# A change to a kernel

A Trainium2 kernel in Tile. Each change is traced through the code before it is run; then its result is given, and at the end why.

## The inputs

From the reference program:

~~~python
D_MODEL = 1024
BATCH = 1
SEQ = 512
DEPTH = 2
N_A = DEPTH // 2
N_B = DEPTH - N_A
PLE_DIM = 256
N_HEADS = 16
HEAD_DIM = 64
ROPE_DIM = 32
QK_DIM = HEAD_DIM + ROPE_DIM
Q_LORA = 384
KV_LORA = 256
MIX_WIDTH = N_HEADS * HEAD_DIM
MLA_IN = Q_LORA + KV_LORA + ROPE_DIM + MIX_WIDTH
SB_IN = 2 * MIX_WIDTH
ROPE_THETA = 10000.0
Q_BLOCK = 128
EPS = 1e-6
kernel_name = "yoco_mla_stickbreaking_hybrid"
_drawn_inputs = setup_inputs
def setup_inputs(seed: int = 0) -> dict:
    key = jax.random.key(seed)
    ks = jax.random.split(key, 24)
    def w(k, shape, fan_in):
        return jax.random.normal(k, shape, jnp.float32) * (fan_in ** -0.5)
    def gain(k, shape):
        return 1.0 + 0.02 * jax.random.normal(k, shape, jnp.float32)
    x = jax.random.normal(ks[0], (BATCH, SEQ, D_MODEL), jnp.float32)
    p = jax.random.normal(ks[1], (DEPTH, BATCH, SEQ, PLE_DIM), jnp.float32)
    offs = jax.random.randint(ks[2], (BATCH, 1), 0, 1024, dtype=jnp.int32)
    positions = offs + jnp.arange(SEQ, dtype=jnp.int32)[None, :]
    return {
        "x": x,
        "p": p,
        "positions": positions,
        "mla_ln_g": gain(ks[3], (N_A, D_MODEL)),
        "mla_w_in": w(ks[4], (N_A, D_MODEL, MLA_IN), D_MODEL),
        "mla_q_norm_g": gain(ks[5], (N_A, Q_LORA)),
        "mla_kv_norm_g": gain(ks[6], (N_A, KV_LORA)),
        "mla_w_q_up": w(ks[7], (N_A, Q_LORA, N_HEADS * QK_DIM), Q_LORA),
        "mla_w_kv_up": w(ks[8], (N_A, KV_LORA, N_HEADS * 2 * HEAD_DIM), KV_LORA),
        "mla_q_head_g": gain(ks[9], (N_A, QK_DIM)),
        "mla_k_head_g": gain(ks[10], (N_A, QK_DIM)),
        "mla_w_out": w(ks[11], (N_A, MIX_WIDTH, D_MODEL), MIX_WIDTH),
        "kv_ln_g": gain(ks[12], (D_MODEL,)),
        "w_kv_shared": w(ks[13], (D_MODEL, 2 * MIX_WIDTH), D_MODEL),
        "sb_ln_g": gain(ks[14], (N_B, D_MODEL)),
        "sb_w_in": w(ks[15], (N_B, D_MODEL, SB_IN), D_MODEL),
        "sb_w_out": w(ks[16], (N_B, MIX_WIDTH, D_MODEL), MIX_WIDTH),
        "ple_w_proj": w(ks[17], (DEPTH, PLE_DIM, D_MODEL), PLE_DIM),
        "ple_w_gate": w(ks[18], (DEPTH, D_MODEL, D_MODEL), D_MODEL),
    }
def setup_inputs(seed=0):
    import zlib
    import numpy as np
    out = dict(_drawn_inputs(seed))
    spreads = {}
    factors = {'mla_ln_g': 8.0,
     'mla_q_norm_g': 8.0,
     'mla_kv_norm_g': 8.0,
     'mla_q_head_g': 8.0,
     'mla_k_head_g': 8.0,
     'kv_ln_g': 8.0,
     'sb_ln_g': 8.0}
    for name, (base, spread) in spreads.items():
        noise = np.random.default_rng([zlib.crc32(name.encode()), seed]).standard_normal(out[name].shape)
        drawn = base * np.exp(spread * noise) if base else spread * noise
        out[name] = __import__('jax').numpy.asarray(drawn.astype(out[name].dtype))
    for name, factor in factors.items():
        out[name] = (out[name] * factor).astype(out[name].dtype)
    return out
~~~

## The kernel

This version passes the check below. Parts that the changes do not touch are left out, as marked.

~~~python
from contextlib import contextmanager
import concourse.bass as bass
from concourse import mybir
from concourse.masks import make_identity
F32 = mybir.dt.float32
F32R = mybir.dt.float32r
BF16 = mybir.dt.bfloat16
I32 = mybir.dt.int32
AF = mybir.ActivationFunctionType
ALU = mybir.AluOpType
AX = mybir.AxisListType
PSUM = bass.MemoryType.PSUM
DRAM = bass.MemoryType.DRAM
P = 128
S = 512
D = 1024
NK = D // P
NT = S // P
NH = 16
HD = 64
RD = 32
QK = HD + RD
QL = 384
KL = 256
GH = 4
NG = NH // GH
EPS = 1e-6
NEG = -1.0e30
NCOL = 29
C_LN, C_QN, C_KVN, C_KVLN, C_SBLN = 0, 8, 11, 13, 21
INV_FREQ = [1.0, 0.5623413324356079, 0.3162277638912201, 0.17782793939113617, 0.10000000149011612,
# ... lines 32 to 34 left out
PTC = 11 * P
WARM = 10
MLA_LEAD = (4, 4, 2)
MLA_PRIO = (50, 50, 50, 50)
MLA_FILL = (0, 100)
SB_PREP = 60
GATES = (4, 1, 1, 2, 0)
HALVES = (0, 0, 2, 6)
EMBEDS = (0, 8, 9)
SPREAD = "gst"
SPREAD_PLE = "gstt"
def _two_pi_parts():
    import math
    rest = 2.0 * math.pi
    parts = []
    for _ in range(2):
        e = math.floor(math.log2(abs(rest)))
        q = 2.0 ** (e - 11)
        c = round(rest / q) * q
        parts.append(c)
        rest -= c
    parts.append(rest)
    return parts
def f32(ap):
    return ap.bitcast(F32)
def trunk_kernel(tc, A):
    from contextlib import ExitStack
    with ExitStack() as ctx:
        Trunk(ctx, tc, A).run()
class Trunk:
    def __init__(self, ctx, tc, A):
        self.tc, self.nc, self.A = tc, tc.nc, A
        self.cp = ctx.enter_context(tc.tile_pool(name="cp", bufs=1))
        self.sp = ctx.enter_context(tc.tile_pool(name="sp", bufs=1))
        self.pp = ctx.enter_context(tc.tile_pool(name="pp", bufs=1, space=PSUM))
        self.dp = ctx.enter_context(tc.tile_pool(name="dp", bufs=1, space=DRAM))
        self.n = 0
        self.lin = False
        self.last_pe = None
    BUFS = {"A": 8, "B": 10, "qk": 8, "hat": 6, "gate": 8, "v": 2, "f": 6, "e": 12, "ws": 3, "wh": 2, "wl": 2, "R": 1,
            "sm": 16, "smg": 3, "g": 2, "s": 2, "t": 3, "o": 1}
    def t(self, shape, dt, tag):
        self.n += 1
        return self.sp.tile(shape, dt, tag=tag, name=f"{tag}{self.n}", bufs=self.BUFS[tag])
    def ps(self, shape, tag):
        self.n += 1
        return self.pp.tile(shape, F32, tag=tag, name=f"{tag}{self.n}", bufs=self.BUFS[tag])
    @contextmanager
    def pri(self, d):
        self.tc.cur_priority += d
        yield
        self.tc.cur_priority -= d
    def gps(self, shape):
        tag = self.cyc[0]
        self.cyc = self.cyc[1:] + tag
        return self.ps(shape, tag)
    def const(self, shape, dt, name):
        return self.cp.tile(shape, dt, tag=name, name=name)
    def pe(self, ins):
        if self.lin:
            if self.last_pe is not None:
                self.tc.add_manual_dep(ins.ins, self.last_pe.name,
                                       mybir.DependencyInfo(mybir.DependencyClass.NoSync, mybir.DependencyReason.DATA),
                                       reason="order")
            self.last_pe = ins.ins
        return ins
    def mm(self, *a, **kw):
        return self.pe(self.nc.tensor.matmul(*a, **kw))
    def tr(self, *a):
        return self.pe(self.nc.tensor.transpose(*a))
    def mm3(self, ps, wh, wl, xh, xl, first, last):
        mm = self.mm
        mm(ps, lhsT=wh, rhs=xh, start=first, stop=False)
        mm(ps, lhsT=wh, rhs=xl, start=False, stop=False)
        mm(ps, lhsT=wl, rhs=xh, start=False, stop=last)
    def split_w(self, src, shape, lo_engine=None):
        nc = self.nc
        lo_engine = lo_engine or self.lo_engine
        wh = self.t(shape, F32R, "wh")
        wl = self.t(shape, F32R, "wl")
        nc.scalar.copy(out=wh, in_=src)
        lo_engine.tensor_tensor(out=wl, in0=src, in1=f32(wh), op=ALU.subtract)
        return wh, wl
    def load_w(self, src, shape):
        ws = self.t(shape, F32, "ws")
        self.nc.sync.dma_start(out=ws, in_=src)
        return ws
    def split_act(self, src, tag, scale=None, lo_engine=None):
        nc = self.nc
        if tag == "A":
# ... lines 125 to 134 left out
        return hi, lo
    def gemm(self, w_dram, acts, evac, first=None):
        for m in range(w_dram.shape[0]):
            self.gemm_chunk(w_dram[m], m, acts, evac, k0=first(m) if first else 0)
    def gemm_chunk(self, *args, **kw):
        for _ in self.gemm_gen(*args, **kw):
            pass
    def gemm_gen(self, w_dram, m, acts, evac, gain=None, k0=0, k1=NK, parts=1, fine=False):
        nc = self.nc
        nk = k1 - k0
        with self.pri(-self.wp):
            ws = self.load_w(w_dram[:, k0:k1], [P, nk, P])
            lo_engine = None
            if gain is not None:
                nc.gpsimd.tensor_tensor(out=ws, in0=ws, in1=gain.unsqueeze(2).to_broadcast((P, nk, P)), op=ALU.mult)
                lo_engine = self.sb_lo
            wh, wl = self.split_w(ws, [P, nk, P], lo_engine)
        w = S // parts
        for i in range(parts):
            cs = slice(i * w, (i + 1) * w)
            ps = self.gps([P, w])
            for k in range(nk):
                xh, xl = acts[k0 + k]
                with self.pri(self.mp):
                    self.mm3(ps, wh[:, k], wl[:, k], xh[:, cs], xl[:, cs], k == 0, k == nk - 1)
                if (fine or k == NK // 2 - 1) and k < nk - 1:
                    yield
            with self.pri(-self.wp):
                evac(m, ps, cs) if parts > 1 else evac(m, ps)
    def row_of(self, col):
        nc = self.nc
        ps = self.ps([P, S], "o")
        for t in range(NT):
            nc.tensor.transpose(ps[:, t * P:(t + 1) * P], col[:, t:t + 1].to_broadcast((P, P)), self.ident)
        r = self.t([P, S], F32, "R")
        nc.scalar.copy(out=r, in_=ps)
        return r
    def setup(self):
        nc, A = self.nc, self.A
        self.maskb = self.const([P, S], BF16, "maskb")
        nc.vector.memset(self.maskb, 0.0)
        idle = self.maskb[:, 0:S - P]
        wps = self.ps([P, S - P], "t")
        nc.scalar.activation(self.const([P, 1], F32, "tbl"), idle[:, 0:1], AF.Square)
        for _ in range(WARM):
            nc.tensor.matmul(wps, lhsT=idle[:, 0:P], rhs=idle, start=True, stop=True)
        self.ident = self.const([P, P], F32, "ident")
        make_identity(nc, self.ident)
        self.ones = self.const([P, P], F32, "ones")
        nc.vector.memset(self.ones, 1.0)
        self.mhalf = self.const([P, 1], F32, "mhalf")
        nc.vector.memset(self.mhalf, -0.5)
        self.mask = self.const([P, S], BF16, "mask")
        nc.gpsimd.memset(self.mask, 0.0)
        nc.gpsimd.affine_select(out=self.mask[:, S - P:S], in_=self.mask[:, S - P:S], pattern=[[-1, P]],
                                compare_op=ALU.is_ge, fill=NEG, base=0, channel_multiplier=1)
        nc.gpsimd.affine_select(out=self.maskb[:, S - P:S], in_=self.maskb[:, S - P:S], pattern=[[-1, P]],
                                compare_op=ALU.not_equal, fill=1.0, base=0, channel_multiplier=1)
        self.maskp = self.const([P, 3 * P], BF16, "maskp")
        nc.vector.memset(self.maskp, 0.0)
        for c in (1, 2):
            d = self.maskp[:, c * P:(c + 1) * P]
            nc.gpsimd.affine_select(out=d, in_=d, pattern=[[-1, P]], compare_op=ALU.not_equal, fill=1.0, base=0,
                                    channel_multiplier=1)
        self.pt = []
        for i in range(2):
            pair = []
            for nm in "hl":
                t = self.const([P, PTC], F32R, f"pt{nm}{i}")
                nc.vector.memset(f32(t[:, 9 * P:10 * P]), 0.0)
                pair.append(t)
            self.pt.append(pair)
    def load_small(self):
        nc, A = self.nc, self.A
        self.hg = self.const([QK, 2], F32, "hg")
        nc.sync.dma_start(out=self.hg, in_=A["head_cols"])
        self.grow = self.const([P, 2 * RD], F32, "grow")
        nc.sync.dma_start(out=self.grow, in_=A["rope_gains"].to_broadcast((P, 2 * RD)))
        self.pos = self.const([P, NT], I32, "pos")
        nc.sync.dma_start(out=self.pos, in_=A["positions"])
    def rope_tables(self):
        nc = self.nc
        v = nc.vector
        H = RD // 2
# ... lines 219 to 256 left out
    def rope(self, out, x, ct, st):
        nc = self.nc
        H = RD // 2
        t1 = self.t(list(x.shape), F32, "f")
        if len(x.shape) == 4:
            ct, st = [a.unsqueeze(2).to_broadcast(x.shape) for a in (ct, st)]
        lo, hi = [(slice(None),) * (len(x.shape) - 1) + (q,) for q in (slice(0, H), slice(H, RD))]
        nc.gpsimd.tensor_tensor(out=t1[lo], in0=x[hi], in1=st[lo], op=ALU.mult)
        nc.gpsimd.tensor_tensor(out=t1[hi], in0=x[lo], in1=st[hi], op=ALU.mult)
        nc.gpsimd.tensor_tensor(out=out, in0=x, in1=ct, op=ALU.mult)
        nc.gpsimd.tensor_tensor(out=out, in0=out, in1=t1, op=ALU.add)
    def mla_in(self):
        nc, A = self.nc, self.A
        gc = self.const([P, NCOL], F32, "gc")
        self.gc = gc
        MC = (QL + KL) // P
        tags = "ggssttt"
        acc = [self.ps([P, S], x) for x in tags[:MC]]
        xacts = []
        sqx = self.t([P, S], F32, "f")
        xss = []
        def square(k):
            if k == 0:
                nc.scalar.activation(sqx, xss[k], AF.Square)
            else:
                sq = self.t([P, S], F32, "f")
                nc.scalar.activation(sq, xss[k], AF.Square)
                nc.gpsimd.tensor_tensor(out=sqx, in0=sqx, in1=sq, op=ALU.add)
# ... lines 285 to 311 left out
        self.xacts = xacts
# ... lines 313 to 323 left out
                nc.scalar.activation(s2, acc[m], AF.Square)
                nc.gpsimd.tensor_tensor(out=sqs[-1], in0=sqs[-1], in1=s2, op=ALU.add)
        self.cq, self.ckv = lats[:QL // P], lats[QL // P:]
        sps = self.ps([P, 3, NT], "o")
        for i, sq in enumerate([sqx] + sqs):
            for t in range(NT):
                nc.tensor.matmul(sps[:, i, t:t + 1], lhsT=sq[:, t * P:(t + 1) * P], rhs=self.ones[:, 0:1],
# ... lines 331 to 335 left out
        vx, vq, vkv, exx, euq, t0, skv2, krc = [w[:, i] for i in range(8)]
# ... lines 337 to 340 left out
        v.tensor_scalar(out=euq, in0=vq, scalar1=EPS, scalar2=None, op0=ALU.mult)
        self.euq = euq
        sx = self.const([P, 2, NT], F32, "sxkv")
        nc.gpsimd.tensor_tensor(out=sx[:, 0], in0=vx, in1=self.mhalf.to_broadcast((P, NT)), op=ALU.pow)
        nc.gpsimd.tensor_tensor(out=sx[:, 1], in0=vkv, in1=self.mhalf.to_broadcast((P, NT)), op=ALU.pow)
        self.sx, self.skv = sx[:, 0], sx[:, 1]
        v.scalar_tensor_tensor(out=skv2, in0=self.skv, scalar=1.0 / QK, in1=self.skv, op0=ALU.mult, op1=ALU.mult)
        self.skv2 = skv2
        self.R1 = self.row_of(self.sx)
# ... lines 350 to 355 left out
    def k_rope(self):
        nc, v = self.nc, self.nc.vector
        t0, krc = self.krw
        ws = self.load_w(self.A["w_r"], [P, NK, RD])
        wr = self.t([P, NK, 2 * RD], F32R, "wh")
        nc.scalar.copy(out=wr[:, :, 0:RD], in_=ws)
        v.tensor_tensor(out=wr[:, :, RD:2 * RD], in0=ws, in1=f32(wr[:, :, 0:RD]), op=ALU.subtract)
        kt = self.ps([2 * RD, S], "t")
        for k in range(NK):
            for i, x in enumerate(self.xacts[k]):
                nc.tensor.matmul(kt, lhsT=wr[:, k], rhs=x, start=(k == 0 and i == 0), stop=(k == NK - 1 and i == 1))
        krt = self.t([2 * RD, S], F32, "f")
        nc.scalar.copy(out=krt, in_=kt)
        kps = self.ps([P, NT, 2 * RD], "t")
        for t in range(NT):
            nc.tensor.transpose(kps[:, t], krt[:, t * P:(t + 1) * P], self.ident[0:2 * RD, 0:2 * RD])
        kr = self.const([P, NT, RD], F32, "kr")
        nc.scalar.copy(out=kr, in_=kps[:, :, RD:2 * RD])
        v.tensor_tensor(out=kr, in0=kps[:, :, 0:RD], in1=kr, op=ALU.add)
        ksq = self.t([P, NT, RD], F32, "f")
        v.tensor_tensor(out=ksq, in0=kr, in1=kr, op=ALU.mult)
        v.tensor_reduce(t0, ksq, axis=AX.X, op=ALU.add)
        v.tensor_tensor(out=krc, in0=self.sx, in1=self.sx, op=ALU.mult)
        v.scalar_tensor_tensor(out=krc, in0=krc, scalar=1.0 / QK, in1=t0, op0=ALU.mult, op1=ALU.mult)
        v.tensor_scalar(out=krc, in0=krc, scalar1=EPS, scalar2=None, op0=ALU.add)
        self.krc = krc
        self.rope_tables()
        self.krot = self.const([P, NT, RD], F32, "krot")
        self.rope(self.krot, kr, *self.tabs[1])
    def gate_raw(self, R, tag):
        def evac(m, ps):
            g = self.t([P, S], F32, tag)
            self.nc.vector.tensor_tensor(out=g, in0=ps, in1=R, op=ALU.mult)
            self.gates[m] = g
        return evac
    def silu(self, m):
        nc = self.nc
        sg = self.t([P, S], F32, "f")
        nc.scalar.activation(sg, self.gates[m], AF.Sigmoid)
        nc.gpsimd.tensor_tensor(out=self.gates[m], in0=self.gates[m], in1=sg, op=ALU.mult)
    def gated(self, m):
        o = self.outs[m]
        e = self.nc.gpsimd if m < NK - 1 else self.nc.vector
        e.tensor_tensor(out=o, in0=o, in1=self.gates[m], op=ALU.mult)
        self.og[m] = self.split_act(o, "A")
    def mla_group(self, g, res):
        nc, A, v = self.nc, self.A, self.nc.vector
# ... lines 403 to 406 left out
        sm = self.t([P, 8, NT * GH], F32, "smg")
        ssq, uq, rq, ssk, uk, rk, fa, fb = [sm[:, i] for i in range(8)]
        for t in range(NT):
            ts = slice(t * P, (t + 1) * P)
            ps = self.gps([P, GH * QK])
            for k in range(3):
                ch, cl = self.cq[k]
                with self.pri(self.mp):
                    self.mm3(ps, ch[:, ts], cl[:, ts], wqh[:, k], wql[:, k], k == 0, k == 2)
            sq = self.t([P, GH, QK], F32, "f")
            nc.scalar.activation(sq, ps, AF.Square)
            for i in range(2):
# ... lines 419 to 422 left out
        b4 = lambda a: a.unsqueeze(2).to_broadcast((P, NT, GH))
        r4 = lambda a: a.rearrange("p (t h) -> p t h", t=NT)
        v.scalar_tensor_tensor(out=r4(uq), in0=r4(ssq), scalar=1.0 / QK, in1=b4(self.euq), op0=ALU.mult, op1=ALU.add)
        nc.gpsimd.tensor_tensor(out=rq, in0=uq, in1=self.mhalf.to_broadcast((P, NT * GH)), op=ALU.pow)
        v.tensor_scalar(out=uq, in0=rq, scalar1=-1.0, scalar2=None, op0=ALU.mult)
        for i, q in enumerate(qn):
            self.rope(q[:, :, :, HD:QK], q[:, :, :, HD:QK], *self.tabs[0])
# ... lines 430 to 434 left out
        V = self.t([P, NT, GH, 2 * HD], F32R, "v")
        for t in range(NT):
            ts = slice(t * P, (t + 1) * P)
            ps = self.gps([P, 2, GH, HD])
            for k in range(2):
                ch, cl = self.ckv[k]
                with self.pri(self.mp):
                    self.mm3(ps, ch[:, ts], cl[:, ts], wkh[:, k], wkl[:, k], k == 0, k == 1)
            sq = self.t([P, GH, HD], F32, "f")
            nc.scalar.activation(sq, ps[:, 0], AF.Square)
            for i in range(2):
# ... lines 446 to 449 left out
                yield
        v.tensor_tensor(out=r4(uk), in0=r4(ssk), in1=b4(self.skv2), op=ALU.mult)
        v.tensor_tensor(out=r4(uk), in0=r4(uk), in1=b4(self.krc), op=ALU.add)
        nc.gpsimd.tensor_tensor(out=rk, in0=uk, in1=self.mhalf.to_broadcast((P, NT * GH)), op=ALU.pow)
        v.tensor_tensor(out=r4(fa), in0=r4(rk), in1=b4(self.skv), op=ALU.mult)
        v.tensor_tensor(out=r4(fb), in0=r4(rk), in1=b4(self.sx), op=ALU.mult)
        eng = v if g < NG - 1 else nc.gpsimd
# ... lines 457 to 463 left out
    def v_evac(self, V, ps, scale):
        nc = self.nc
        hi, lo, src = V[:, :, 0:HD], V[:, :, HD:2 * HD], ps
        nc.scalar.activation(hi, src, AF.Copy, scale=scale)
        nc.vector.scalar_tensor_tensor(out=lo, in0=src, scalar=scale, in1=f32(hi), op0=ALU.mult, op1=ALU.subtract)
    def head_t(self, src, hh, scale):
        nc = self.nc
        ps = self.ps([QK, S], "t")
        for t in range(NT):
            nc.tensor.transpose(ps[:, t * P:(t + 1) * P], src[hh // 2][:, t, hh % 2], self.ident)
        hi = self.t([QK, S], F32R, "qk")
        lo = self.t([QK, S], F32R, "qk")
        if scale is None:
# ... lines 477 to 481 left out
        return hi, lo
    def pt_evac(self, h, u, e, e0=None):
        nc = self.nc
        pt = self.pt[h % 2]
        if u == 0:
            blocks = [(e, c) for c in (2, 0, 1)] if e0 is None else [(e0, 0), (e, 0), (e, 1)]
        else:
            blocks = [(e, c) for c in (1, 0, 2, 3)[:u + 2]]
        ps = self.ps([P, len(blocks), P], "t")
        for i, (src, c) in enumerate(blocks):
            self.tr(ps[:, i], src[:, c * P:(c + 1) * P], self.ident)
        if u == 0:
            views = [x[:, 0:3 * P].rearrange("p (i q) -> p i q", q=P) for x in pt]
        else:
            views = [x[:, 3 * P:PTC].rearrange("p (i q) -> p i q", q=2 * P)[:, 0:u + 2, (u - 1) * P:u * P] for x in pt]
        nc.scalar.copy(out=views[0], in_=ps)
        nc.vector.tensor_tensor(out=views[1], in0=ps, in1=f32(views[0]), op=ALU.subtract)
    def av(self, h, V):
        nc = self.nc
        pt = self.pt[h % 2]
        hh = h % GH
        ps = self.ps([P, S], "o")
        for c in range(NT):
            q0 = (0, 1, 2, 2)[c] * P
            for i, x in enumerate(pt):
                if c == 0:
                    rhs = x[:, 0:10 * P].rearrange("p (i q) -> p i q", q=5 * P)[:, :, 0:2 * P]
                else:
                    rhs = x[:, (2, 7, 9)[c - 1] * P:(5, 9, 11)[c - 1] * P]
                self.mm(ps[:, q0:S], lhsT=V[:, c, hh], rhs=rhs,
                                 start=(c == 0 and i == 0), stop=(c == NT - 1 and i == 1))
        main, rest = (slice(0, HD), slice(HD, P)) if h % 2 == 0 else (slice(HD, P), slice(0, HD))
        if h % 2 == 0:
            self.outs[h // 2] = self.t([P, S], F32, self.out_tag)
        tmp = self.outs[h // 2]
        nc.scalar.copy(out=tmp[main], in_=ps[rest])
        nc.vector.tensor_tensor(out=tmp[main], in0=ps[main], in1=tmp[main], op=ALU.add)
    def mla_prep(self, h, qn, kn, sm, V):
        hh = h % GH
        return self.head_t(qn, hh, self.hs) + self.head_t(kn, hh, None) + (sm, V)
    def mla_front(self, h, j, qh, ql, kh, kl, sm, V):
        nc, v = self.nc, self.nc.vector
        n = (j + 1) * P
        nn = max(n, 2 * P)
        js = slice(j * P, n)
        ps = self.ps([P, S], "s")
        self.mm3(ps[:, 0:nn], qh[:, js], ql[:, js], kh[:, 0:nn], kl[:, 0:nn], True, True)
        e = self.t([P, S], F32, "e")
        st = self.t([P, 4], F32, "sm")
        v.tensor_tensor_reduce(out=e[:, 0:n], in0=ps[:, 0:n], in1=self.mask[:, S - n:S], scale=1.0, scalar=-3.0e38,
                               op0=ALU.add, op1=ALU.max, accum_out=st[:, 0:1])
        i = j * GH + h % GH
        v.tensor_scalar(out=st[:, 1:2], in0=st[:, 0:1], scalar1=sm[:, 1, i:i + 1], scalar2=None, op0=ALU.mult)
        nc.scalar.activation(e[:, 0:n], e[:, 0:n], AF.Exp, bias=st[:, 1:2], scale=sm[:, 2, i:i + 1],
                             accum_out=st[:, 2:3])
        v.reciprocal(out=st[:, 3:4], in_=st[:, 2:3])
        if j >= (2 if h < NH // 2 else 0):
            nc.gpsimd.tensor_scalar(out=e[:, 0:n], in0=e[:, 0:n], scalar1=st[:, 3:4], scalar2=1.0,
                                    op0=ALU.mult, op1=ALU.mult)
        else:
            v.tensor_scalar(out=e[:, 0:n], in0=e[:, 0:n], scalar1=st[:, 3:4], scalar2=None, op0=ALU.mult)
        return e
    def sb_group(self, g, res):
        nc, A, v = self.nc, self.A, self.nc.vector
        ks, qs = {}, {}
        def k_evac(m, ps):
            r = self.t([P, S], F32, "f")
            v.tensor_tensor(out=r, in0=ps, in1=self.R2, op=ALU.mult)
            ks[m] = self.split_act(r, "B")
        def q_evac(m, ps):
            qs[m] = self.split_act(ps, "qk")
        gkv = self.gc[:, C_KVLN:C_KVLN + NK]
        gsb = self.gc[:, C_SBLN:C_SBLN + NK]
        for m in (2 * g, 2 * g + 1):
            yield from self.gemm_gen(A["w_k"][m], m, self.x2, k_evac, gkv, fine=True)
            yield
        for m in (2 * g, 2 * g + 1):
            yield from self.gemm_gen(A["w_sq"][m], m, self.x2, q_evac, gsb, fine=True)
            yield
        V = self.t([P, NT, GH, 2 * HD], F32R, "v")
        res[:] = [qs, ks, V]
        halves = []
# ... lines 564 to 579 left out
    def sb_scores(self, u, qs, ks):
        ps = [self.ps([P, S], "s") for _ in range(2)]
        parts = [(1, 0, 2), (0, 2, 2)] if u == 0 else [(u + 1, 0, u + 2)]
        terms = [(qs[0], ks[0]), (qs[0], ks[1]), (qs[1], ks[0])]
        for j, c0, nb in parts:
            for i, (q, k) in enumerate(terms):
                for hh in range(2):
                    rows = slice(hh * HD, (hh + 1) * HD)
                    self.mm(ps[hh][:, c0 * P:(c0 + nb) * P], lhsT=q[rows, j * P:(j + 1) * P],
                            rhs=k[rows, 0:nb * P], start=i == 0, stop=i == 2, tile_position=(hh * HD, 0))
        return ps
# ... lines 591 to 612 left out
    def sb_layer(self, windows, pair):
        NU = 3
        GS = NU * GH // 2
        N = NU * NH // 2
        bs, ready = {}, None
        for i in range(N + 2):
            n, gen = windows[min(i // GS, len(windows) - 1)]
            turns = GS if i < N else 2
            step = i % GS if i < N else i - N
            quota = n * (step + 1) // turns - n * step // turns
            marks = [quota * x // 6 for x in range(7)]
            def fill(a, z):
                for _ in range(marks[z] - marks[a]):
                    next(gen, None)
            if i < N:
                m, u = divmod(i, NU)
                qs, ks, V = self.groups[i // GS]
                bs[i] = self.sb_front(u, self.sb_scores(u, qs[m], ks[m]))
            fill(0, 1)
            if ready is not None:
                self.av(2 * ready, self.groups[ready // 2][2])
            fill(1, 3)
            b = i - 1
            if 0 <= b < N:
                e = bs.pop(b)
                self.pt_evac(2 * (b // NU), b % NU, e[0])
            fill(3, 4)
            if ready is not None:
                self.av(2 * ready + 1, self.groups[ready // 2][2])
                pair(ready)
                ready = None
            fill(4, 5)
            if 0 <= b < N:
                self.pt_evac(2 * (b // NU) + 1, b % NU, e[1])
                if b % NU == NU - 1:
                    ready = b // NU
            fill(5, 6)
            if i < N and i % GS == GS - 1 or i == N + 1:
                for _ in gen:
                    pass
    def pp_gemm(self, i, halves=(0, 1), early="B", fine=False):
        nc, A = self.nc, self.A
        pacts = []
        ps = self.load_w(A["pT"][i], [P, 2, S])
        for k in range(2):
            pacts.append(self.split_act(ps[:, k], "B"))
        if halves[0] == 0:
            self.ppt = [None] * NK
        for half in halves:
            if half:
                big = self.t([P, NK // 2, S], F32, "v")
            wh, wl = self.split_w(self.load_w(A["w_pp"][i, half], [P, 4, 2, P]), [P, 4, 2, P])
            for mc in range(4):
                ps = self.gps([P, S])
                for k in range(2):
                    xh, xl = pacts[k]
                    self.mm3(ps, wh[:, mc, k], wl[:, mc, k], xh, xl, k == 0, k == 1)
                    if fine and k == 0:
                        yield
                o = self.t([P, S], F32, early) if half == 0 else big[:, mc]
                nc.scalar.copy(out=o, in_=ps)
                self.ppt[half * 4 + mc] = o
                if fine or mc % 2:
                    yield
    def out_half(self, m, w_out, resid, tag):
        nc = self.nc
        def evac(m, ps):
            xs = self.t([P, S], F32, "f")
            nc.sync.dma_start(out=xs, in_=resid[m])
            self.part[m] = self.t([P, S], F32, tag)
            nc.vector.tensor_tensor(out=self.part[m], in0=ps, in1=xs, op=ALU.add)
        self.gemm_chunk(w_out[m], m, self.og, evac, k0=0, k1=NK // 2)
    def out_ple(self, i, w_out, resid, w_gate, finish, last_parts):
        nc, A, v = self.nc, self.A, self.nc.vector
        x1 = [None] * NK
        big = self.t([P, NK // 2, S], F32, "v")
        full = [big[:, m] if m < NK // 2 else self.t([P, S + 8], F32, "e")[:, 0:S] for m in range(NK)]
        def evac(m, ps):
            src = self.part.get(m)
            if src is None:
                src = self.t([P, S], F32, "f")
                nc.sync.dma_start(out=src, in_=resid[m])
            v.tensor_tensor(out=full[m], in0=ps, in1=src, op=ALU.add)
            x1[m] = self.split_act(full[m], ("qk", "gate"))
        self.lo_engine = v
        self.gemm(w_out, self.og, evac, lambda m: NK // 2 if m in self.part else 0)
        def evac2(m, ps, cs=slice(0, S)):
            g = self.t([P, S], F32, "f")[:, cs]
            nc.scalar.activation(g, ps, AF.Sigmoid)
            e = v if m == NK - 1 else nc.gpsimd
            e.tensor_tensor(out=g, in0=g, in1=self.ppt[m][:, cs], op=ALU.mult)
            v.tensor_tensor(out=g, in0=g, in1=full[m][:, cs], op=ALU.add)
            finish(m, g, cs)
        for m in range(NK):
            self.gemm_chunk(w_gate[m], m, x1, evac2, parts=last_parts if m == NK - 1 else 1)
    def layer(self, windows, prep, front, pair, prep_lead, lead, av_lag, off):
        hp = self.tc.high_priority
        heads, es = {}, {}
        NS = NH * NT
        GS = GH * NT
        done = [0] * NG
        for i in range(-prep_lead, NS + lead + av_lag):
            ip = i + prep_lead
            if ip < NS:
                g = ip // GS
                if ip % NT == 0:
                    with hp(offset=off[0]):
                        heads[ip // NT] = prep(ip // NT, *self.groups[g])
                n, gen = windows[g]
                while done[g] * GS < n * (ip % GS + 1):
                    next(gen, None)
                    done[g] += 1
                if ip % GS == GS - 1:
                    for _ in gen:
                        pass
            if 0 <= i < NS:
                with hp(offset=off[1]):
                    es[i] = front(i // NT, i % NT, *heads[i // NT])
            b = i - lead
            if 0 <= b < NS:
                h, j = divmod(b, NT)
                if j > 0:
                    with hp(offset=off[2]):
                        self.pt_evac(h, j - 1, es.pop(b), es.pop(b - 1) if j == 1 else None)
            c = b - av_lag
            if 0 <= c < NS and c % NT == NT - 1:
                h = c // NT
                with hp(offset=off[3]):
                    self.av(h, heads[h][-1])
                if h % 2:
                    pair(h // 2)
    def chain(self, *parts):
        for p in parts:
            if callable(p):
                p()
                yield
            else:
                yield from p
                yield
    def run(self):
        nc, A, v = self.nc, self.A, self.nc.vector
        self.lo_engine = nc.vector
        self.cyc = "g"
        self.wp, self.mp = 0, 0
        self.sb_lo = nc.vector
        self.xres = [A["xT"][m][:, 0:S] for m in range(NK)]
        self.setup()
        self.mla_in()
        self.gates, self.outs, self.og = [[None] * NK for _ in range(3)]
        self.groups = [[] for _ in range(NG)]
        self.out_tag = "f"
        self.part = {}
        def half(m):
            self.out_half(m, A["w_o"][0], self.xres, "gate" if m < NK // 2 else "hat")
        def gate1(m, act):
            yield from self.gemm_gen(A["w_g"][m], m, self.xacts, self.gate_raw(self.R1, "gate"))
            if act:
                self.silu(m)
        def silus():
            for m in range(GATES[0], NK):
                self.silu(m)
        grp = lambda g: self.mla_group(g, self.groups[g])
        self.k_rope()
        self.cyc = SPREAD
        for _ in grp(0):
            pass
        for m in range(GATES[0]):
            for _ in gate1(m, True):
                pass
        windows = []
        self.ppg = self.pp_gemm(0)
        m0 = GATES[0]
        for w in range(NG):
            parts, n = [], 0
            if w + 1 < NG:
                parts.append(grp(w + 1))
                n += 8
            for m in range(m0, m0 + GATES[w + 1]):
                parts.append(gate1(m, False))
                n += 2
            if m0 < NK and m0 + GATES[w + 1] == NK:
                parts.append(silus)
                n += 1
            m0 += GATES[w + 1]
            for m in range(sum(HALVES[:w]), sum(HALVES[:w + 1])):
                parts.append(lambda m=m: half(m))
                n += 1
            if w == NG - 1:
                pg = lambda: next(self.ppg, None)
                for x in EMBEDS:
                    parts.insert(x, pg)
                    n += 1
            windows.append((n, self.chain(*parts)))
        self.cyc = "g"
        self.wp, self.mp = MLA_FILL
        self.lo_engine = nc.gpsimd
        self.layer(windows, self.mla_prep, self.mla_front, self.gated, *MLA_LEAD, MLA_PRIO)
        self.cyc = SPREAD_PLE
        self.wp, self.mp = 0, 0
        for _ in self.ppg:
            pass
        x2d = self.dp.tile([NK, P, S], F32, tag="x2d", name="x2d")
        self.x2 = [None] * NK
        sqx = self.t([P, S], F32, "f")
        def fin0(m, x, cs):
            nc.sync.dma_start(out=x2d[m], in_=x)
            self.x2[m] = self.split_act(x, "A")
            if m == 0:
                nc.scalar.activation(sqx, x, AF.Square)
            else:
                sq = self.t([P, S], F32, "f")
                nc.scalar.activation(sq, x, AF.Square)
                nc.gpsimd.tensor_tensor(out=sqx, in0=sqx, in1=sq, op=ALU.add)
        self.out_ple(0, A["w_o"][0], self.xres, A["w_pg"][0], fin0, 1)
        for _ in self.pp_gemm(1, (0,), "hat"):
            pass
        sps = self.ps([P, NT], "o")
        for t in range(NT):
            nc.tensor.matmul(sps[:, t:t + 1], lhsT=sqx[:, t * P:(t + 1) * P], rhs=self.ones[:, 0:1],
                             start=True, stop=True)
        r2 = self.const([P, NT], F32, "r2")
        v.tensor_scalar(out=r2, in0=sps, scalar1=1.0 / D, scalar2=EPS, op0=ALU.mult, op1=ALU.add)
        nc.gpsimd.tensor_tensor(out=r2, in0=r2, in1=self.mhalf.to_broadcast((P, NT)), op=ALU.pow)
        self.r2 = r2
        self.R2 = self.row_of(r2)
        self.qsc = self.const([P, 2, NT], F32, "qsc")
        for i, x in enumerate((-(HD ** -0.5), HD ** -0.5)):
            v.tensor_scalar(out=self.qsc[:, i], in0=r2, scalar1=x, scalar2=None, op0=ALU.mult)
        self.gates, self.outs, self.og = [[None] * NK for _ in range(3)]
        self.groups = [[] for _ in range(NG)]
        self.out_tag = "gate"
        gsb = self.gc[:, C_SBLN:C_SBLN + NK]
        def gate2(m):
            yield from self.gemm_gen(A["w_sg"][m], m, self.x2, self.gate_raw(self.R2, "f"), gsb, fine=True)
            self.silu(m)
            if m in ready:
                self.gated(m)
        ready = set()
        def pair2(m):
            ready.add(m)
            if self.gates[m] is not None:
                self.gated(m)
        grp = lambda g: self.sb_group(g, self.groups[g])
        self.cyc = SPREAD
        for _ in grp(0):
# ... lines 858 to 860 left out
        windows = [(48, grp(1)),
                   (57, self.chain(gate2(0), grp(2))),
                   (57, self.chain(gate2(1), grp(3))),
                   (48, self.chain(*[gate2(m) for m in range(2, NK)])),
                   (8, self.pp_gemm(1, (1,), fine=True))]
        self.lin, self.wp = True, SB_PREP
        self.sb_layer(windows, pair2)
        self.lin, self.wp = False, 0
        self.cyc = SPREAD_PLE
        def fin1(m, x, cs):
            nc.sync.dma_start(out=A["out"][m][:, cs], in_=x)
        self.out_ple(1, A["w_o"][1], x2d, A["w_pg"][1], fin1, 2)
# ... lines 873 to 876 left out
    def wst(w):
        k, m = w.shape
        return c(w.reshape(k // P, P, m // P, P).transpose(2, 1, 0, 3))
    def cols(g):
        return g.reshape(-1, P).T
# ... lines 882 to 904 left out
def kernel(**inputs):
# ... lines 906 to 911 left out
    A = {}
    for n, a in arrays.items():
        A[n] = nc.dram_tensor(f"in_{n}", a.shape, mybir.dt.from_np(a.dtype), kind="ExternalInput").ap()
    A["out"] = nc.dram_tensor("out", [NK, P, S], F32, kind="ExternalOutput").ap()
# ... lines 916 to 921 left out
~~~

## The check

Each version is built for the chip and then run in the instruction-level simulator with its race detector on. The run must end, and the outputs must be finite and agree with the reference within bounds. A version can fail by a data race, a semaphore race, a deadlock, NaN or inf, wrong values, a read of memory that it has not written, or a refusal by the build. The simulator fills memory that was never written with NaN and refuses most reads of bytes that still belong to an earlier tile. Tile gives a tile its slot at its first write; tiles of one tag take their slots in the order in which the code first writes them, while other ready work may be reordered; a deadlock over slots is found when the kernel is built.

## Change 1, to the kernel above

~~~diff
--- before.py
+++ after.py
@@ -35,14 +35,10 @@
 PTC = 11 * P
 WARM = 10
 MLA_LEAD = (4, 4, 2)
-MLA_PRIO = (50, 50, 50, 50)
-MLA_FILL = (0, 100)
+MLA_PREP = 60
 SB_PREP = 60
-GATES = (4, 1, 1, 2, 0)
-HALVES = (0, 0, 2, 6)
-EMBEDS = (0, 8, 9)
 SPREAD = "gst"
-SPREAD_PLE = "gstt"
+SPREAD_PLE = "gsttt"
 def _two_pi_parts():
     import math
     rest = 2.0 * math.pi
@@ -71,8 +67,8 @@
         self.n = 0
         self.lin = False
         self.last_pe = None
-    BUFS = {"A": 8, "B": 10, "qk": 8, "hat": 6, "gate": 8, "v": 2, "f": 6, "e": 12, "ws": 3, "wh": 2, "wl": 2, "R": 1,
-            "sm": 16, "smg": 3, "g": 2, "s": 2, "t": 3, "o": 1}
+    BUFS = {"A": 8, "B": 10, "qk": 8, "hat": 6, "gate": 8, "v": 2, "f": 6, "e": 8, "ws": 3, "wh": 3, "wl": 3, "R": 1,
+            "sm": 16, "smg": 3, "g": 2, "s": 2, "t": 4}
     def t(self, shape, dt, tag):
         self.n += 1
         return self.sp.tile(shape, dt, tag=tag, name=f"{tag}{self.n}", bufs=self.BUFS[tag])
@@ -139,7 +135,7 @@
     def gemm_chunk(self, *args, **kw):
         for _ in self.gemm_gen(*args, **kw):
             pass
-    def gemm_gen(self, w_dram, m, acts, evac, gain=None, k0=0, k1=NK, parts=1, fine=False):
+    def gemm_gen(self, w_dram, m, acts, evac, gain=None, k0=0, k1=NK, parts=1):
         nc = self.nc
         nk = k1 - k0
         with self.pri(-self.wp):
@@ -155,15 +151,14 @@
             ps = self.gps([P, w])
             for k in range(nk):
                 xh, xl = acts[k0 + k]
-                with self.pri(self.mp):
-                    self.mm3(ps, wh[:, k], wl[:, k], xh[:, cs], xl[:, cs], k == 0, k == nk - 1)
-                if (fine or k == NK // 2 - 1) and k < nk - 1:
+                self.mm3(ps, wh[:, k], wl[:, k], xh[:, cs], xl[:, cs], k == 0, k == nk - 1)
+                if k < nk - 1:
                     yield
             with self.pri(-self.wp):
                 evac(m, ps, cs) if parts > 1 else evac(m, ps)
     def row_of(self, col):
         nc = self.nc
-        ps = self.ps([P, S], "o")
+        ps = self.ps([P, S], "t")
         for t in range(NT):
             nc.tensor.transpose(ps[:, t * P:(t + 1) * P], col[:, t:t + 1].to_broadcast((P, P)), self.ident)
         r = self.t([P, S], F32, "R")
@@ -182,8 +177,6 @@
         make_identity(nc, self.ident)
         self.ones = self.const([P, P], F32, "ones")
         nc.vector.memset(self.ones, 1.0)
-        self.mhalf = self.const([P, 1], F32, "mhalf")
-        nc.vector.memset(self.mhalf, -0.5)
         self.mask = self.const([P, S], BF16, "mask")
         nc.gpsimd.memset(self.mask, 0.0)
         nc.gpsimd.affine_select(out=self.mask[:, S - P:S], in_=self.mask[:, S - P:S], pattern=[[-1, P]],
@@ -324,7 +317,7 @@
                 nc.scalar.activation(s2, acc[m], AF.Square)
                 nc.gpsimd.tensor_tensor(out=sqs[-1], in0=sqs[-1], in1=s2, op=ALU.add)
         self.cq, self.ckv = lats[:QL // P], lats[QL // P:]
-        sps = self.ps([P, 3, NT], "o")
+        sps = self.ps([P, 3, NT], "t")
         for i, sq in enumerate([sqx] + sqs):
             for t in range(NT):
                 nc.tensor.matmul(sps[:, i, t:t + 1], lhsT=sq[:, t * P:(t + 1) * P], rhs=self.ones[:, 0:1],
@@ -341,8 +334,8 @@
         v.tensor_scalar(out=euq, in0=vq, scalar1=EPS, scalar2=None, op0=ALU.mult)
         self.euq = euq
         sx = self.const([P, 2, NT], F32, "sxkv")
-        nc.gpsimd.tensor_tensor(out=sx[:, 0], in0=vx, in1=self.mhalf.to_broadcast((P, NT)), op=ALU.pow)
-        nc.gpsimd.tensor_tensor(out=sx[:, 1], in0=vkv, in1=self.mhalf.to_broadcast((P, NT)), op=ALU.pow)
+        v.tensor_scalar(out=sx[:, 0], in0=vx, scalar1=-0.5, scalar2=None, op0=ALU.pow)
+        v.tensor_scalar(out=sx[:, 1], in0=vkv, scalar1=-0.5, scalar2=None, op0=ALU.pow)
         self.sx, self.skv = sx[:, 0], sx[:, 1]
         v.scalar_tensor_tensor(out=skv2, in0=self.skv, scalar=1.0 / QK, in1=self.skv, op0=ALU.mult, op1=ALU.mult)
         self.skv2 = skv2
@@ -411,8 +404,9 @@
             ps = self.gps([P, GH * QK])
             for k in range(3):
                 ch, cl = self.cq[k]
-                with self.pri(self.mp):
-                    self.mm3(ps, ch[:, ts], cl[:, ts], wqh[:, k], wql[:, k], k == 0, k == 2)
+                self.mm3(ps, ch[:, ts], cl[:, ts], wqh[:, k], wql[:, k], k == 0, k == 2)
+                if k < 2:
+                    yield
             sq = self.t([P, GH, QK], F32, "f")
             nc.scalar.activation(sq, ps, AF.Square)
             for i in range(2):
@@ -423,7 +417,7 @@
         b4 = lambda a: a.unsqueeze(2).to_broadcast((P, NT, GH))
         r4 = lambda a: a.rearrange("p (t h) -> p t h", t=NT)
         v.scalar_tensor_tensor(out=r4(uq), in0=r4(ssq), scalar=1.0 / QK, in1=b4(self.euq), op0=ALU.mult, op1=ALU.add)
-        nc.gpsimd.tensor_tensor(out=rq, in0=uq, in1=self.mhalf.to_broadcast((P, NT * GH)), op=ALU.pow)
+        v.tensor_scalar(out=rq, in0=uq, scalar1=-0.5, scalar2=None, op0=ALU.pow)
         v.tensor_scalar(out=uq, in0=rq, scalar1=-1.0, scalar2=None, op0=ALU.mult)
         for i, q in enumerate(qn):
             self.rope(q[:, :, :, HD:QK], q[:, :, :, HD:QK], *self.tabs[0])
@@ -438,8 +432,9 @@
             ps = self.gps([P, 2, GH, HD])
             for k in range(2):
                 ch, cl = self.ckv[k]
-                with self.pri(self.mp):
-                    self.mm3(ps, ch[:, ts], cl[:, ts], wkh[:, k], wkl[:, k], k == 0, k == 1)
+                self.mm3(ps, ch[:, ts], cl[:, ts], wkh[:, k], wkl[:, k], k == 0, k == 1)
+                if k == 0:
+                    yield
             sq = self.t([P, GH, HD], F32, "f")
             nc.scalar.activation(sq, ps[:, 0], AF.Square)
             for i in range(2):
@@ -450,7 +445,7 @@
                 yield
         v.tensor_tensor(out=r4(uk), in0=r4(ssk), in1=b4(self.skv2), op=ALU.mult)
         v.tensor_tensor(out=r4(uk), in0=r4(uk), in1=b4(self.krc), op=ALU.add)
-        nc.gpsimd.tensor_tensor(out=rk, in0=uk, in1=self.mhalf.to_broadcast((P, NT * GH)), op=ALU.pow)
+        v.tensor_scalar(out=rk, in0=uk, scalar1=-0.5, scalar2=None, op0=ALU.pow)
         v.tensor_tensor(out=r4(fa), in0=r4(rk), in1=b4(self.skv), op=ALU.mult)
         v.tensor_tensor(out=r4(fb), in0=r4(rk), in1=b4(self.sx), op=ALU.mult)
         eng = v if g < NG - 1 else nc.gpsimd
@@ -470,7 +465,7 @@
         nc = self.nc
         ps = self.ps([QK, S], "t")
         for t in range(NT):
-            nc.tensor.transpose(ps[:, t * P:(t + 1) * P], src[hh // 2][:, t, hh % 2], self.ident)
+            self.tr(ps[:, t * P:(t + 1) * P], src[hh // 2][:, t, hh % 2], self.ident)
         hi = self.t([QK, S], F32R, "qk")
         lo = self.t([QK, S], F32R, "qk")
         if scale is None:
@@ -500,7 +495,7 @@
         nc = self.nc
         pt = self.pt[h % 2]
         hh = h % GH
-        ps = self.ps([P, S], "o")
+        ps = self.ps([P, S], "t")
         for c in range(NT):
             q0 = (0, 1, 2, 2)[c] * P
             for i, x in enumerate(pt):
@@ -553,10 +548,10 @@
         gkv = self.gc[:, C_KVLN:C_KVLN + NK]
         gsb = self.gc[:, C_SBLN:C_SBLN + NK]
         for m in (2 * g, 2 * g + 1):
-            yield from self.gemm_gen(A["w_k"][m], m, self.x2, k_evac, gkv, fine=True)
+            yield from self.gemm_gen(A["w_k"][m], m, self.x2, k_evac, gkv)
             yield
         for m in (2 * g, 2 * g + 1):
-            yield from self.gemm_gen(A["w_sq"][m], m, self.x2, q_evac, gsb, fine=True)
+            yield from self.gemm_gen(A["w_sq"][m], m, self.x2, q_evac, gsb)
             yield
         V = self.t([P, NT, GH, 2 * HD], F32R, "v")
         res[:] = [qs, ks, V]
@@ -650,7 +645,7 @@
             if i < N and i % GS == GS - 1 or i == N + 1:
                 for _ in gen:
                     pass
-    def pp_gemm(self, i, halves=(0, 1), early="B", fine=False):
+    def pp_gemm(self, i, halves=(0, 1), early="B"):
         nc, A = self.nc, self.A
         pacts = []
         ps = self.load_w(A["pT"][i], [P, 2, S])
@@ -667,13 +662,12 @@
                 for k in range(2):
                     xh, xl = pacts[k]
                     self.mm3(ps, wh[:, mc, k], wl[:, mc, k], xh, xl, k == 0, k == 1)
-                    if fine and k == 0:
+                    if k == 0:
                         yield
                 o = self.t([P, S], F32, early) if half == 0 else big[:, mc]
                 nc.scalar.copy(out=o, in_=ps)
                 self.ppt[half * 4 + mc] = o
-                if fine or mc % 2:
-                    yield
+                yield
     def out_half(self, m, w_out, resid, tag):
         nc = self.nc
         def evac(m, ps):
@@ -681,7 +675,7 @@
             nc.sync.dma_start(out=xs, in_=resid[m])
             self.part[m] = self.t([P, S], F32, tag)
             nc.vector.tensor_tensor(out=self.part[m], in0=ps, in1=xs, op=ALU.add)
-        self.gemm_chunk(w_out[m], m, self.og, evac, k0=0, k1=NK // 2)
+        yield from self.gemm_gen(w_out[m], m, self.og, evac, k0=0, k1=NK // 2)
     def out_ple(self, i, w_out, resid, w_gate, finish, last_parts):
         nc, A, v = self.nc, self.A, self.nc.vector
         x1 = [None] * NK
@@ -705,55 +699,53 @@
             finish(m, g, cs)
         for m in range(NK):
             self.gemm_chunk(w_gate[m], m, x1, evac2, parts=last_parts if m == NK - 1 else 1)
-    def layer(self, windows, prep, front, pair, prep_lead, lead, av_lag, off):
-        hp = self.tc.high_priority
+    def mla_layer(self, windows, pair):
+        prep_lead, lead, av_lag = MLA_LEAD
         heads, es = {}, {}
         NS = NH * NT
         GS = GH * NT
-        done = [0] * NG
         for i in range(-prep_lead, NS + lead + av_lag):
             ip = i + prep_lead
-            if ip < NS:
-                g = ip // GS
-                if ip % NT == 0:
-                    with hp(offset=off[0]):
-                        heads[ip // NT] = prep(ip // NT, *self.groups[g])
-                n, gen = windows[g]
-                while done[g] * GS < n * (ip % GS + 1):
+            w = min(ip // GS, len(windows) - 1)
+            n, gen = windows[w]
+            turns = GS if w < NG else lead + av_lag
+            step = ip - w * GS
+            quota = n * (step + 1) // turns - n * step // turns
+            marks = [quota * x // 4 for x in range(5)]
+            def fill(a):
+                for _ in range(marks[a + 1] - marks[a]):
                     next(gen, None)
-                    done[g] += 1
-                if ip % GS == GS - 1:
-                    for _ in gen:
-                        pass
+            if ip < NS and ip % NT == 0:
+                heads[ip // NT] = self.mla_prep(ip // NT, *self.groups[ip // GS])
+            fill(0)
             if 0 <= i < NS:
-                with hp(offset=off[1]):
-                    es[i] = front(i // NT, i % NT, *heads[i // NT])
+                es[i] = self.mla_front(i // NT, i % NT, *heads[i // NT])
+            fill(1)
             b = i - lead
             if 0 <= b < NS:
                 h, j = divmod(b, NT)
                 if j > 0:
-                    with hp(offset=off[2]):
-                        self.pt_evac(h, j - 1, es.pop(b), es.pop(b - 1) if j == 1 else None)
+                    self.pt_evac(h, j - 1, es.pop(b), es.pop(b - 1) if j == 1 else None)
+            fill(2)
             c = b - av_lag
             if 0 <= c < NS and c % NT == NT - 1:
                 h = c // NT
-                with hp(offset=off[3]):
-                    self.av(h, heads[h][-1])
+                self.av(h, heads[h][-1])
                 if h % 2:
                     pair(h // 2)
+            fill(3)
+            if w < NG and step == GS - 1 or i == NS + lead + av_lag - 1:
+                for _ in gen:
+                    pass
     def chain(self, *parts):
         for p in parts:
-            if callable(p):
-                p()
-                yield
-            else:
-                yield from p
-                yield
+            yield from p
+            yield
     def run(self):
         nc, A, v = self.nc, self.A, self.nc.vector
         self.lo_engine = nc.vector
         self.cyc = "g"
-        self.wp, self.mp = 0, 0
+        self.wp = 0
         self.sb_lo = nc.vector
         self.xres = [A["xT"][m][:, 0:S] for m in range(NK)]
         self.setup()
@@ -763,54 +755,29 @@
         self.out_tag = "f"
         self.part = {}
         def half(m):
-            self.out_half(m, A["w_o"][0], self.xres, "gate" if m < NK // 2 else "hat")
-        def gate1(m, act):
-            yield from self.gemm_gen(A["w_g"][m], m, self.xacts, self.gate_raw(self.R1, "gate"))
-            if act:
-                self.silu(m)
-        def silus():
-            for m in range(GATES[0], NK):
+            return self.out_half(m, A["w_o"][0], self.xres, "gate" if m < NK // 2 else "hat")
+        def gates(*ms):
+            for m in ms:
+                yield from self.gemm_gen(A["w_g"][m], m, self.xacts, self.gate_raw(self.R1, "gate"))
+                yield
+            for m in ms:
                 self.silu(m)
         grp = lambda g: self.mla_group(g, self.groups[g])
         self.k_rope()
         self.cyc = SPREAD
         for _ in grp(0):
             pass
-        for m in range(GATES[0]):
-            for _ in gate1(m, True):
-                pass
-        windows = []
-        self.ppg = self.pp_gemm(0)
-        m0 = GATES[0]
-        for w in range(NG):
-            parts, n = [], 0
-            if w + 1 < NG:
-                parts.append(grp(w + 1))
-                n += 8
-            for m in range(m0, m0 + GATES[w + 1]):
-                parts.append(gate1(m, False))
-                n += 2
-            if m0 < NK and m0 + GATES[w + 1] == NK:
-                parts.append(silus)
-                n += 1
-            m0 += GATES[w + 1]
-            for m in range(sum(HALVES[:w]), sum(HALVES[:w + 1])):
-                parts.append(lambda m=m: half(m))
-                n += 1
-            if w == NG - 1:
-                pg = lambda: next(self.ppg, None)
-                for x in EMBEDS:
-                    parts.insert(x, pg)
-                    n += 1
-            windows.append((n, self.chain(*parts)))
+        windows = [(45, self.chain(grp(1), gates(0, 1, 2))),
+                   (45, self.chain(grp(2), gates(3, 4, 5))),
+                   (46, self.chain(grp(3), gates(6, 7), half(0), half(1))),
+                   (30, self.chain(*[half(m) for m in range(2, NK)])),
+                   (17, self.pp_gemm(0))]
         self.cyc = "g"
-        self.wp, self.mp = MLA_FILL
+        self.lin, self.wp = True, MLA_PREP
         self.lo_engine = nc.gpsimd
-        self.layer(windows, self.mla_prep, self.mla_front, self.gated, *MLA_LEAD, MLA_PRIO)
+        self.mla_layer(windows, self.gated)
+        self.lin, self.wp = False, 0
         self.cyc = SPREAD_PLE
-        self.wp, self.mp = 0, 0
-        for _ in self.ppg:
-            pass
         x2d = self.dp.tile([NK, P, S], F32, tag="x2d", name="x2d")
         self.x2 = [None] * NK
         sqx = self.t([P, S], F32, "f")
@@ -826,13 +793,13 @@
         self.out_ple(0, A["w_o"][0], self.xres, A["w_pg"][0], fin0, 1)
         for _ in self.pp_gemm(1, (0,), "hat"):
             pass
-        sps = self.ps([P, NT], "o")
+        sps = self.ps([P, NT], "t")
         for t in range(NT):
             nc.tensor.matmul(sps[:, t:t + 1], lhsT=sqx[:, t * P:(t + 1) * P], rhs=self.ones[:, 0:1],
                              start=True, stop=True)
         r2 = self.const([P, NT], F32, "r2")
         v.tensor_scalar(out=r2, in0=sps, scalar1=1.0 / D, scalar2=EPS, op0=ALU.mult, op1=ALU.add)
-        nc.gpsimd.tensor_tensor(out=r2, in0=r2, in1=self.mhalf.to_broadcast((P, NT)), op=ALU.pow)
+        v.tensor_scalar(out=r2, in0=r2, scalar1=-0.5, scalar2=None, op0=ALU.pow)
         self.r2 = r2
         self.R2 = self.row_of(r2)
         self.qsc = self.const([P, 2, NT], F32, "qsc")
@@ -843,7 +810,7 @@
         self.out_tag = "gate"
         gsb = self.gc[:, C_SBLN:C_SBLN + NK]
         def gate2(m):
-            yield from self.gemm_gen(A["w_sg"][m], m, self.x2, self.gate_raw(self.R2, "f"), gsb, fine=True)
+            yield from self.gemm_gen(A["w_sg"][m], m, self.x2, self.gate_raw(self.R2, "f"), gsb)
             self.silu(m)
             if m in ready:
                 self.gated(m)
@@ -862,7 +829,7 @@
                    (57, self.chain(gate2(0), grp(2))),
                    (57, self.chain(gate2(1), grp(3))),
                    (48, self.chain(*[gate2(m) for m in range(2, NK)])),
-                   (8, self.pp_gemm(1, (1,), fine=True))]
+                   (8, self.pp_gemm(1, (1,)))]
         self.lin, self.wp = True, SB_PREP
         self.sb_layer(windows, pair2)
         self.lin, self.wp = False, 0
~~~

### Trace

1. Hunks in order.
- Constants: MLA_PRIO, MLA_FILL, GATES, HALVES and EMBEDS go; `MLA_PREP = 60` appears; SPREAD_PLE becomes "gsttt".
- BUFS: e 12 to 8, wh and wl 2 to 3, t 3 to 4, o removed.
- gemm_gen: loses `fine` and `mp`, and yields after every k but the last.
- row_of, both `sps` and av: PSUM tag "o" becomes "t".
- mhalf goes; the gpsimd `pow` calls become vector `tensor_scalar(... op0=ALU.pow)`.
- mla_group: extra yields inside both k loops.
- head_t: transposes go through `self.tr`.
- sb_group, gate2, pp_gemm: `fine` dropped; pp_gemm yields at k == 0 and after every mc.
- out_half becomes a generator.
- layer becomes mla_layer with quotas; chain takes generators only.
- run: new windows, and `self.lin, self.wp = True, MLA_PREP` around the MLA layer.

2. PSUM space. g 2 + s 2 + t 4 = 8 banks, equal to the old 2 + 2 + 3 + 1. The Trainium skill's PSUM page gives 8 banks of 2 KiB per partition, so the pool fits exactly. Every printed "o" user has moved to "t".

3. SBUF space. e loses 4 × 2080 = 8320 B. wh and wl each gain one slot of about 4.6 KB if the q-up weights are [P, 3, 384]. Growth is under 1 KiB. The total cannot be formed, because split_act and others are partly left out.

4. `pow` on vector. The operands are SBUF fp32 tiles with immediate scalars, and in and out have equal shapes. r2 is in place at the same addresses. No mhalf reader is left in the printed lines. Legal as far as shown.

5. Python-side order in mla_layer. The pair call for m happens at c = 8m+7, so i = 8m+13 and ip = 8m+17. Gates 0-2 are finished by ip 15 and pair(0) is at 17. Gates 3-5 are finished by 31, and pair(3) is at 41. Gates 6 and 7 are finished by 47, and pair(6) is at 65. half(0) reads og[0..3]; og[3] is set at ip 41, and half(0) starts around call 38 of 46, in step 13, ip 45. No None is unpacked.

6. The last window: ip 64..73, w = 4, turns = 6, n = 17. The quotas exhaust the generator by step 5; steps past 5 only call `next` on the exhausted generator, and the drain at i == 69 finds nothing left. This holds.

7. e with 8 slots in the MLA layer. At front i the live tiles are i-4..i, plus i-5 when i-4 has j = 1: six at most. The tiles that `es.pop` takes have their last readers in `pt_evac` in the same turn. Enough. sb_front is left out, so its own demand for e is not judged.

8. qk and hat. A head takes four qk tiles, two heads fit, and prep of head 2 at ip 8 follows head 0's last front at ip 7. On hat, the next group's kn tiles come no earlier than call 13, which is step 4, after prep of head 1 at the start of step 4. Both release orders agree with PE order.

9. Now the new PE order. With `self.lin` True, each `self.mm` and `self.tr` gets a dependency on the previous one, so TensorE instructions are scheduled strictly in code order throughout mla_layer. The kv matmuls, the av matmuls and the head transposes are all in that chain. Question: does any early PE instruction wait for a slot that only a later PE instruction releases?

10. Tag "v" has 2 slots. V0 comes from grp(0) before the layer and V1 from grp(1) in window 0. V2 comes from grp(2), first in window 1: `windows = [..., (45, self.chain(grp(2), gates(3, 4, 5))), ...]`. V2's first write must wait for V0's release.

V0's last reader is av(3), through `self.av(h, heads[h][-1])`: c = 15, b = 17, i = 21, ip = 25, which is step 9 of window 1, between fill(2) and fill(3).

11. When does grp(2) produce its kv chunks? Quotas in window 1 are 45·(step+1)//16: the cumulative count is 11 after step 3, 14 after 4, 16 after 5, 19 after 6, 25 after 8.

The q loop makes two printed yields per t, plus one in the partly left-out lines. One per t matches the author's n: 12 + 7 in grp, 1 from chain, 24 in gates, 1 from chain, total 45. So q takes calls 1-12; kv t = 0 takes 13-14, t = 1 takes 15-16, and t = 2 starts in call 17, in step 6, ip 22. That is three turns before av(3).

12. What does kv t = 2 need? `ps = self.gps([P, 2, GH, HD])` with `self.cyc = "g"` set before the layer, hence tag "g", 2 slots. The t = 0 and t = 1 tiles hold both. Each tile's ps[:, 1] half must be drained into V by v_evac (`nc.scalar.activation(hi, src, AF.Copy, scale=scale)`, then the vector op on the same src). The call itself lies in left-out lines, but its signature takes V and ps, and ps is a per-t local, so t = 0's bank is released only once V2 is written.

13. Closing the ring:
- the kv t = 2 matmul waits for a "g" slot;
- the "g" slot waits for v_evac of kv t = 0;
- v_evac waits for V2's "v" slot;
- that slot waits for av(3), the last reader of V0;
- the av(3) matmuls come after the kv t = 2 matmul on the linear PE chain.
Each edge is either a release or a manual dependency, so no reordering of other engines breaks it.

14. Sensitivity to the unseen yields. Were there two hidden yields per t, t = 2 would start at call 16 + 6 + 1 = 23, in step 8 (cumulative 25), ip 24, still ahead of av(3). With fewer hidden yields it comes earlier still. The old code had no such chain in this layer: `lin` was False there, so av(3) could be scheduled ahead of the kv matmuls.

15. Remaining places. The outs tiles in "f": outs[0..3] wait for "A" slots until gate 7's matmuls, about step 12 of window 2 (ip 44), and outs[4] comes at ip 45. Four of six f slots are held, which leaves two cycling. Tight, but not a cycle. The gate and hat parts of the halves follow releases already issued. In the stick-breaking layer the yields match the old `fine=True` pattern, so its order stays as before.

16. Weighing. No wrong value or unwritten read was found. The slot cycle in window 1 holds on every schedule, because the PE order is fixed by dependencies, and such a cycle is found at build. The forecast is a deadlock over "v" and "g" slots against the linear PE order, at grp(2)'s kv chunk t = 2.

Verdict before the run: it deadlocks (chance of passing: 7 in 100).

### Result

The version deadlocked.

~~~text
DeadlockException: Deadlock detected!
Tile A249_1282 (needed by I-1283, InstTensorCopy from kernel.py::126) is waiting for a slot of tag 'A' of pool 'sp' (bufs=8); all of that tag's slots are held by A10_124, A17_156, A22_184, A28_213, A34_242, A40_271, A46_300, A52_329.
Tile v279_1411 (needed by I-1424, InstActivation from kernel.py::462) is waiting for a slot of tag 'v' of pool 'sp' (bufs=2); all of that tag's slots are held by v101_612, v146_815.
Tile g293_1480 (needed by I-1481, InstMatmult from kernel.py::98) is waiting for a slot of tag 'g' of pool 'pp' (bufs=2); all of that tag's slots are held by g280_1412, g285_1437.
Tile wh348_1745 (needed by I-1747, InstTensorCopy from kernel.py::111) is waiting for a slot of tag 'wh' of pool 'sp' (bufs=3); all of that tag's slots are held by wh275_1405, wh303_1543, wh326_1648.
Tile ws441_2176 (needed by I-2177, InstDMACopy from kernel.py::116) is waiting for a slot of tag 'ws' of pool 'sp' (bufs=3); all of that tag's slots are held by ws347_1743, ws375_1867, ws414_2045.
If the tiles on a line above must be live at the same time, raise bufs= for their tag or give some of them another tag.
  line 883, in kernel: with tile.TileContext(nc, schedule_with_timeline_sim=True) as tc:
~~~

## Trying a fix

Steps 10 to 13 found this ring: v279_1411 waits behind v101_612 and v146_815, and g293_1480 behind g280_1412 and g285_1437. The repair must put V2's chunks after av(3), and likewise V3's after av(7): gates first in both windows, without new slots.

~~~diff
--- before.py
+++ after.py
@@ -769,6 +769,6 @@
             pass
         windows = [(45, self.chain(grp(1), gates(0, 1, 2))),
-                   (45, self.chain(grp(2), gates(3, 4, 5))),
-                   (46, self.chain(grp(3), gates(6, 7), half(0), half(1))),
+                   (45, self.chain(gates(3, 4, 5), grp(2))),
+                   (46, self.chain(gates(6, 7), grp(3), half(0), half(1))),
                    (30, self.chain(*[half(m) for m in range(2, NK)])),
                    (17, self.pp_gemm(0))]
~~~

With one left-out yield per q chunk, grp(2) reaches its kv matmuls at call 38, step 13, and grp(3) at call 30, step 10; av(3) and av(7) both come in step 9. Gates 6 and 7 now end by ip 37, so the A slots free earlier, and half(0) stays near call 38. Counts and space are unchanged. Open risks are the left-out demand of sb_front on eight e slots and the SBUF total. The fault itself should be closed. Chance of passing: 80 in 100.

The patched version was refused by the build.

~~~text
DOES NOT COMPILE: (TensorScalarPtr: I-414)Source Kernel "kernel:"File "kernel.py",line 337 [INTERNAL_ERROR] [NCC_IXCG864] ISA check failed
 6# 0x000055F5965DF59B in bin/walrus_driver
[cut]
~~~

### A second try, on top of the first

The first fault is gone: the version now builds past slot allocation, and another fault that the deadlock hid shows. Counting from the hunk header `+334`, line 337 is `v.tensor_scalar(out=sx[:, 0], in0=vx, scalar1=-0.5, scalar2=None, op0=ALU.pow)`; the message calls I-414 a TensorScalarPtr and says its ISA check failed. The change set this off by replacing the Pool `tensor_tensor` with `ALU.pow` that the passing kernel used. VectorE `tensor_scalar` calls with mult and add pass in that kernel, so `ALU.pow` is the likely objection; the cut message names no field. The repair has to supply the power in an accepted form. The same form stands at `sx[:, 1]`, `rq`, `rk` and `r2`, so all five return to Pool with the `mhalf` operand.

~~~diff
--- before.py
+++ after.py
@@ -178,4 +178,6 @@
         self.ones = self.const([P, P], F32, "ones")
         nc.vector.memset(self.ones, 1.0)
+        self.mhalf = self.const([P, 1], F32, "mhalf")
+        nc.vector.memset(self.mhalf, -0.5)
         self.mask = self.const([P, S], BF16, "mask")
         nc.gpsimd.memset(self.mask, 0.0)
@@ -335,6 +337,6 @@
         self.euq = euq
         sx = self.const([P, 2, NT], F32, "sxkv")
-        v.tensor_scalar(out=sx[:, 0], in0=vx, scalar1=-0.5, scalar2=None, op0=ALU.pow)
-        v.tensor_scalar(out=sx[:, 1], in0=vkv, scalar1=-0.5, scalar2=None, op0=ALU.pow)
+        nc.gpsimd.tensor_tensor(out=sx[:, 0], in0=vx, in1=self.mhalf.to_broadcast((P, NT)), op=ALU.pow)
+        nc.gpsimd.tensor_tensor(out=sx[:, 1], in0=vkv, in1=self.mhalf.to_broadcast((P, NT)), op=ALU.pow)
         self.sx, self.skv = sx[:, 0], sx[:, 1]
         v.scalar_tensor_tensor(out=skv2, in0=self.skv, scalar=1.0 / QK, in1=self.skv, op0=ALU.mult, op1=ALU.mult)
@@ -418,5 +420,5 @@
         r4 = lambda a: a.rearrange("p (t h) -> p t h", t=NT)
         v.scalar_tensor_tensor(out=r4(uq), in0=r4(ssq), scalar=1.0 / QK, in1=b4(self.euq), op0=ALU.mult, op1=ALU.add)
-        v.tensor_scalar(out=rq, in0=uq, scalar1=-0.5, scalar2=None, op0=ALU.pow)
+        nc.gpsimd.tensor_tensor(out=rq, in0=uq, in1=self.mhalf.to_broadcast((P, NT * GH)), op=ALU.pow)
         v.tensor_scalar(out=uq, in0=rq, scalar1=-1.0, scalar2=None, op0=ALU.mult)
         for i, q in enumerate(qn):
@@ -446,5 +448,5 @@
         v.tensor_tensor(out=r4(uk), in0=r4(ssk), in1=b4(self.skv2), op=ALU.mult)
         v.tensor_tensor(out=r4(uk), in0=r4(uk), in1=b4(self.krc), op=ALU.add)
-        v.tensor_scalar(out=rk, in0=uk, scalar1=-0.5, scalar2=None, op0=ALU.pow)
+        nc.gpsimd.tensor_tensor(out=rk, in0=uk, in1=self.mhalf.to_broadcast((P, NT * GH)), op=ALU.pow)
         v.tensor_tensor(out=r4(fa), in0=r4(rk), in1=b4(self.skv), op=ALU.mult)
         v.tensor_tensor(out=r4(fb), in0=r4(rk), in1=b4(self.sx), op=ALU.mult)
@@ -800,5 +802,5 @@
         r2 = self.const([P, NT], F32, "r2")
         v.tensor_scalar(out=r2, in0=sps, scalar1=1.0 / D, scalar2=EPS, op0=ALU.mult, op1=ALU.add)
-        v.tensor_scalar(out=r2, in0=r2, scalar1=-0.5, scalar2=None, op0=ALU.pow)
+        nc.gpsimd.tensor_tensor(out=r2, in0=r2, in1=self.mhalf.to_broadcast((P, NT)), op=ALU.pow)
         self.r2 = r2
         self.R2 = self.row_of(r2)
~~~

All five calls take exactly the form that the passing kernel built and ran, and `mhalf` is written in setup before any reader. The values are the same inverse square roots. The constant returns to a pool that has evidently just fitted, for at most a small padded slot. Every new window, quota and the linear PE order stay. The remaining risk is a refusal later in the build, or a race in the simulator, that line 337 hid. Chance of passing: 90 in 100.

The patched version passed the check.

The run confirms that the patched version builds and computes within bounds; it was not run on a chip. The reorder cures the ring: gates come first, V2 and V3 later, with the linear TensorE chain and all slot counts kept. The first try asked for more than the ring does: the chunks t = 0 and t = 1 still find "g" slots, so only t = 2 and any other matmul that needs a "g" slot after t = 1 has to come after av(3). The Pool form cures the refusal, but gives up moving the power to VectorE. Neither the window 2 reorder nor any single one of the five power calls was tested alone. Naming `ALU.pow` as the objection stays an inference.

## Why change 1 failed

The rule comes from the code and the first message: a fixed engine order may not put an instruction that must wait, directly or through other slots, for the new claimant of a slot ahead of the reader that releases that slot. Here the claimant of the "v" slot is an evacuation on ScalarE, and the TensorE instruction that waits behind it is the kv matmul of t = 2. Before the change `lin` was False in this layer, so av(3) could be scheduled ahead of the kv matmuls that the code writes earlier.

A second fault lay behind the first, since the instruction check comes after the slots are assigned. An operation that one engine and instruction form accept is not thereby legal in another. The kernel had computed its powers with a Pool `tensor_tensor` and the constant `mhalf`; the build refused the VectorE `tensor_scalar` that replaced it, and accepted the version once all five calls had the Pool form again.

The "A", "wh" and "ws" lines are likely waiters behind the ring.

On a chip. The build stops while the instructions are being ordered, so no program exists and nothing reaches a chip.

The trace in hindsight. The forecast of a deadlock was right, and steps 10 to 13 decided it. Step 14 had already shown that the ring survives either yield count.

Step 4 did not hold: it took the VectorE power as legal from its shapes, dtypes and addresses, and the build refused it. Those say nothing of whether the engine's instruction form takes the operation.

Steps 3, 8, 11, 12 and 15 rested partly on left-out lines. The pass shows that the space, the eight "e" slots and the "f" and "hat" slots suffice in the patched version. It does not settle the "f" doubt for the order as first written, since the patched version runs gates 6 and 7 earlier.

To carry over. When a change forces TensorE into code order, for each multi-buffered tag find the new tile's first write and the old tile's last matmul reader. If PSUM slots run out while their evacuation waits for the new tile, any matmul needing another such slot must be written after that reader. When a change moves an operation to another engine or instruction form, look for that same operation in that same form in a version that builds; matching shapes and dtypes do not show that it is accepted.
